# A change to a kernel

A Trainium2 kernel in Tile. Each change is traced through the code before it is run; then its result is given, and at the end why.

## The inputs

From the reference program:

~~~python
D_MODEL = 1024
BATCH = 1
SEQ = 256
DEPTH = 2
N_META = 16
BLK = 128
PAD = BLK - N_META
ROPE_THETA = 10000.0
EPS = 1e-6
NEG = -1e30
FOX_HEADS = 8
FOX_DH = 64
MLA_HEADS = 8
MLA_NOPE = 64
MLA_ROPE = 32
MLA_V = 64
MLA_QLORA = 384
MLA_KVLORA = 256
SWA_HEADS = 8
SWA_KV_HEADS = 2
SWA_DH = 64
WINDOW = 128
BRANCH_W = 512
N_BRANCH = 3
SPLIT_SIZES = (
    FOX_HEADS * FOX_DH, FOX_HEADS * FOX_DH, FOX_HEADS * FOX_DH, FOX_HEADS, BRANCH_W,
    MLA_QLORA, MLA_KVLORA, MLA_ROPE, BRANCH_W,
    SWA_HEADS * SWA_DH, SWA_KV_HEADS * SWA_DH, SWA_KV_HEADS * SWA_DH, BRANCH_W,
    N_BRANCH * D_MODEL,
)
N_IN = sum(SPLIT_SIZES)
MIX_W = D_MODEL // 4
N_BRANCH_2 = 4
CHUNK = 64
ROPE_BASE = 10000.0
CONV_K = 4
RET_HEADS = 4
RET_DK = MIX_W // RET_HEADS
RET_DV = MIX_W // RET_HEADS
SSD_HEADS = 4
SSD_P = MIX_W // SSD_HEADS
SSD_N = 128
SSD_GROUPS = 2
SSD_CONV_CH = MIX_W + 2 * SSD_GROUPS * SSD_N
GLA_HEADS = 4
GLA_DK = MIX_W // (2 * GLA_HEADS)
GLA_DV = MIX_W // GLA_HEADS
def setup_inputs(seed=0):
    out = dict(first_inputs(seed))
    for name, value in second_inputs(seed + 1).items():
        if name != "x":
            out[name + "_2"] = value
    return out
def setup_inputs(seed=0):
    import zlib
    import numpy as np
    out = dict(_drawn_inputs(seed))
    spreads = {}
    factors = {'norm_g': 3.106,
     'g_cq': 8.0,
     'g_ckv': 6.299,
     'sinks': 5.607,
     'ret_norm_g_2': 20.437,
     'ssd_conv_b_2': 3.099,
     'ssd_norm_g_2': 11.948,
     'gla_b_alpha_2': 3.5,
     'gla_norm_g_2': 21.0,
     'ml_conv_b_2': 7.532,
     'ml_b_i_2': 64.0,
     'ml_norm_g_2': 22.315,
     'final_norm_g_2': 7.742,
     'ffn_norm_g_2': 6.651}
    for name, (base, spread) in spreads.items():
        noise = np.random.default_rng([zlib.crc32(name.encode()), seed]).standard_normal(out[name].shape)
        drawn = base * np.exp(spread * noise) if base else spread * noise
        out[name] = jnp.asarray(drawn.astype(out[name].dtype))
    for name, factor in factors.items():
        out[name] = (out[name] * factor).astype(out[name].dtype)
    return out
~~~

## The kernel

This version passes the check below. Parts that the changes do not touch are left out, as marked.

~~~python
import itertools
import math
from contextlib import ExitStack
import numpy as np
import concourse.bass as bass
import concourse.tile as tile
from concourse import mybir
F32 = mybir.dt.float32
F32R = mybir.dt.float32r
BF = mybir.dt.bfloat16
U8 = mybir.dt.uint8
I32 = mybir.dt.int32
AF = mybir.ActivationFunctionType
OP = mybir.AluOpType
AX = mybir.AxisListType
PSUM = bass.MemoryType.PSUM
P = 128
D = 1024
S = 256
NM = 16
T1 = S + NM
# ... lines 22 to 32 left out
def shape_tables():
    p = np.arange(P)
    pos = np.arange(T1, dtype=np.float32)
    t = {}
    t["ident"] = np.eye(P)
# ... lines 38 to 45 left out
    inv = np.float32(10000.0) ** (-np.arange(32, dtype=np.float32) / np.float32(32))
    ang = inv[p % 32][:, None] * pos[None, :]
    t["cos"], t["sin"] = np.cos(ang), np.sin(ang)
    inv = np.float32(10000.0) ** (-np.arange(16, dtype=np.float32) / np.float32(16))
    ang = inv[p % 16][:, None] * pos[None, :]
    sign = np.where(p % 32 < 16, -1.0, 1.0)[:, None]
    t["mcos"], t["msin"] = np.cos(ang), np.sin(ang) * sign
# ... lines 53 to 58 stand in the diff
    t["trit"] = np.where(p[None, :] < p[:, None], NEG, 0.0)
    dec = np.zeros((P, 4, 384))
    rel = np.arange(S)[None, :] - p[:, None]
    for h in range(4):
        g = np.log1p(-np.float32(2.0) ** np.float32(-5.0 - h)).astype(np.float32)
        full = np.where(rel >= 0, np.exp(np.maximum(rel, 0).astype(np.float32) * g), 0.0) * 0.125
        dec[:, h, :256] = full
# ... lines 66 to 76 left out
    for n, b in enumerate(LEVELS):
        i = p[p % (2 * b) >= b][None, :]
        lev[:, n] = (j // (2 * b) == i // (2 * b)) & (j % (2 * b) < b)
    t["lev"] = np.concatenate([lev.reshape(P, -1), np.eye(P)], axis=1)
    two = {k: np.ascontiguousarray(v, dtype=np.float32) for k, v in t.items()}
    return one, two
ONE, TWO = shape_tables()
def offsets(tables):
    at, n = {}, 0
    for k, v in tables.items():
        at[k] = (n, n + v.shape[1])
        n += v.shape[1]
    return at, n
AT1, N1 = offsets(ONE)
AT2, N2 = offsets(TWO)
class Rows:
    def __init__(self, raw=None, hi=None, lo=None):
# ... lines 94 to 99 stand in the diff
    def __getitem__(self, key):
        k = key[1]
        return self.parts[k // self.per][(key[0], k % self.per) + tuple(key[2:])]
class Columns:
    def __init__(self, parts):
        self.parts = parts
    def __getitem__(self, key):
        return self.parts[key[2].start // P][key[0], key[1]]
class Kernel:
    def __init__(self, ctx, tc, aps, dump=None):
        self.tc, self.nc, self.a, self.dump, self.ctx = tc, tc.nc, aps, dump or {}, ctx
        self.last = {}
        self.spare = []
        self.ahead = None
        self.held = None
    def in_order(self, out, ins):
        name = out.tensor.name
        prev = self.last.get(name)
        if prev is not None:
            self.tc.add_manual_dep(ins.ins, prev, mybir.DependencyInfo(
                mybir.DependencyClass.NoSync, mybir.DependencyReason.DATA), reason="bank order")
        self.last[name] = ins.ins.name
# ... lines 122 to 124 left out
    def matmul(self, out, lhsT, rhs, start, stop):
        ins = self.nc.tensor.matmul(out, lhsT, rhs, start=start, stop=stop)
        self.in_order(out, ins)
        return ins
    def transpose(self, out, in_, identity):
        self.in_order(out, self.nc.tensor.transpose(out, in_, identity))
    def pool(self, ctx, name, bufs=1, **kw):
# ... lines 132 to 135 left out
        pool, tag, bufs = self.ring, "wraw", self.raw_bufs
# ... lines 137 to 142 left out
        return [self.ring.tile([P, 1024], F32R, tag=t, name=t, bufs=self.hl_bufs) for t in ("whi", "wlo")]
    def weights(self, parts, shape, split=None, by_column=False):
        return self.split_weights(*self.load(parts, shape), shape, SPLIT if split is None else split, by_column)
    def load(self, parts, shape, raw=None):
# ... lines 147 to 149 left out
        if raw is None:
            raw = self.raw_tile()
        rv = raw[:, :n].rearrange(pat, **dims)
        for sl, ap in parts:
            nc.sync.dma_start(sl(rv) if callable(sl) else rv[sl], ap)
        return raw, rv
# ... lines 156 to 159 left out
    def split_weights(self, raw, rv, shape, split, by_column=False, per=None):
        nc = self.nc
        if not split:
            return Rows(rv)
        row = int(np.prod(shape[1:]))
        if by_column:
            parts = []
            for c in range(row // P):
                hi, lo = [t[:, :shape[0] * P].rearrange("p (k n) -> p k n", n=P) for t in self.part_tiles()]
                w = rv[:, :, c * P:c * P + P]
                ins = nc.scalar.activation(hi, w, AF.Copy)
# ... lines 171 to 173 left out
                nc.vector.tensor_tensor(lo, w, hi, op=OP.subtract)
                parts.append(Rows(None, hi, lo))
# ... lines 176 to 178 left out
        for k0 in range(0, shape[0], per):
            n = min(per, shape[0] - k0)
            c0, m = k0 * row, n * row
            hi, lo = self.part_tiles()
            self.last_split = nc.scalar.activation(hi[:, :m], raw[:, c0:c0 + m], AF.Copy)
            nc.vector.tensor_tensor(lo[:, :m], raw[:, c0:c0 + m], hi[:, :m], op=OP.subtract)
            pat, dims = self.view([n] + list(shape[1:]))
            parts.append(Rows(None, hi[:, :m].rearrange(pat, **dims), lo[:, :m].rearrange(pat, **dims)))
        return Blocks(parts, per)
    def mm(self, ps, pairs, first=True, last=True):
        ops = []
        for w, x in pairs:
            if w.hi is not None and x.hi is not None:
                ops += [(w.hi, x.hi), (w.hi, x.lo), (w.lo, x.hi)]
            else:
                ops.append((w.raw, x.raw))
        for i, (l, r) in enumerate(ops):
            self.matmul(ps, l, r, start=first and i == 0, stop=last and i == len(ops) - 1)
    def feat(self, ps, w, c, x, t0, t1, n):
        self.mm(ps, [(w[:, k, c], x[:, k, t0:t1]) for k in range(n)])
# ... lines 199 to 214 left out
        nc.vector.tensor_tensor(rows.lo[key], t, rows.hi[key], op=OP.subtract)
# ... lines 216 to 224 left out
    def rstd(self, pool, srcs, n, t, tag="rs", keep=None, acc=None):
# ... lines 226 to 228 left out
        ps = self.psum("y", 1)
        self.matmul(ps[:, :t], self.ones, acc, start=True, stop=True)
        rs = (keep or pool).tile([P, t], F32, tag=tag, name=tag)
        nc.scalar.activation(rs, ps[:, :t], AF.Ln, bias=self.eps, scale=1.0 / n)
        nc.scalar.activation(rs, rs, AF.Exp, scale=-0.5)
# ... lines 234 to 238 left out
    def next(self, k):
        if self.ahead:
            pool, _, h, srcs, gain, t = self.ahead
# ... lines 242 to 247 left out
    def scaled_rows(self, rows, srcs, gain, ks=range(8)):
        nc = self.nc
        for k in ks:
            s = srcs[k]
            if rows.hi is None:
                nc.vector.tensor_scalar(rows.raw[:, k], s, gain(k), None, op0=OP.mult)
                continue
            self.last_row = nc.scalar.activation(rows.hi[:, k], s, AF.Copy, scale=gain(k))
            nc.vector.scalar_tensor_tensor(rows.lo[:, k], s, gain(k), rows.hi[:, k], op0=OP.mult, op1=OP.subtract)
    def norm(self, pool, rows, srcs, gain, t, tag="rs"):
        rs = self.rstd(pool, srcs, P * len(srcs), t, tag=tag)
        for k, s in enumerate(srcs):
# ... lines 260 to 262 left out
    def bf_parts(self, pool, dst, src, rest, n, t):
        nc = self.nc
        mid = pool.tile([8, t], BF, tag="mid", name="mid")
        nc.scalar.copy(dst[0:n], src)
        nc.vector.tensor_tensor(rest, src, dst[0:n], op=OP.subtract)
        nc.scalar.copy(mid[:n], rest)
        nc.scalar.copy(dst[32:32 + n], rest)
        nc.vector.tensor_tensor(rest, rest, mid[:n], op=OP.subtract)
        nc.scalar.copy(dst[64:64 + n], rest)
    def minus(self, hd, m):
        return self.pick[:, hd:hd + 1].to_broadcast([72, m])
    def psum(self, tag, bufs=2):
        return self.ps.tile([P, 512], F32, tag=tag, name="ps_" + tag, bufs=self.mmb if tag == "mm" else bufs)
    def pmm(self):
        if self.spare:
            tag = self.spare.pop(0)
            if tag != "mm":
                return self.psum(tag)
        return self.psum("mm", self.mmb)
    def gain(self, name, l=0):
        t, base, per = self.vec[name]
        return lambda k: t[:, base + l * per + k:base + l * per + k + 1]
    def neg_softplus(self, pool, z, shape, parts=slice(None), tag="lsp"):
# ... lines 286 to 288 left out
        nc.scalar.activation(e[parts], e[parts], AF.Exp, scale=-1.0)
        nc.scalar.activation(e[parts], e[parts], AF.Ln, bias=self.one[parts])
# ... lines 291 to 294 left out
    def run(self):
# ... lines 296 to 298 left out
        self.ring = self.pool(ctx, "ring")
        self.ps = self.pool(ctx, "ps", space=PSUM)
        self.raw_bufs, self.hl_bufs, self.mmb = 4, 4, 3
        self.turn, self.lent, self.more, self.lender = 0, 0, 0, None
        self.xT = self.per.tile([P, 8, T1], F32, name="xT")
# ... lines 304 to 309 left out
        self.ident = self.per.tile([P, P], F32, name="ident")
        nc.sync.dma_start(self.ident, a["tab1"][:, slice(*AT1["ident"])])
        mixing = ctx.enter_context(ExitStack())
        self.mid = self.pool(mixing, "mid")
        with ExitStack() as c1:
# ... lines 315 to 321 left out
            self.vector_cols(VEC_0, self.vector_rows(VEC_0, nc.scalar, "mg", 1))
            for k in range(8):
                pt = self.psum("pt")
                ks = slice(k * P, (k + 1) * P)
                self.transpose(pt[:, 0:NM], min_[:, ks], self.ident[:NM, :NM])
                self.transpose(pt[:, NM:NM + P], xin[:, 0, ks], self.ident)
                self.transpose(pt[:, NM + P:T1], xin[:, 1, ks], self.ident)
# ... lines 329 to 346 stand in the diff
            self.fcum = self.b1.tile([72, T1], BF, name="fcum")
            nc.gpsimd.memset(self.pick, 0.0)
            nc.gpsimd.memset(self.fcum, 0.0)
            for r in (0, 32, 64):
                nc.gpsimd.tensor_scalar(self.pick[r:r + 8], self.ident[r:r + 8, r:r + 8], -1.0, None, op0=OP.mult)
# ... lines 352 to 366 stand in the diff
                self.hybrid(l)
                if l == 0:
                    self.out_dump("b1_0", self.xT)
            self.out_dump("b1_1", self.xT)
        self.x = [self.xT[:, k, NM:] for k in range(8)]
        lend = ctx.enter_context(ExitStack())
# ... lines 373 to 405 left out
    def vector_rows(self, group, queue, tag, bufs):
        a = self.a
        rows = self.b1.tile([P, P], F32, tag=tag, name="vrows", bufs=bufs)
        base = 0
        for name, r in group:
            ap = a[name]
            pat = ("(k p) -> k p", "l (k p) -> (l k) p", "l i (k p) -> (l i k) p")[len(ap.shape) - 1]
            queue.dma_start(rows[base:base + r], ap.rearrange(pat, p=P))
            base += r
        return rows
    def vector_cols(self, group, rows):
        nc, base = self.nc, 0
        cols = self.per.tile([P, sum(r for _, r in group)], F32, name="vcols_" + group[0][0])
        for name, r in group:
            self.vec[name] = (cols, base, r if name == "final_g" else r // 2)
            base += r
        pt = self.psum("pt")
        self.transpose(pt[:, :base], rows[:base, :], self.ident[:base, :base])
        nc.vector.tensor_copy(cols[:, :base], pt[:, :base])
    def small_vectors(self):
# ... lines 426 to 437 left out
        sk = self.sinks = self.per.tile([P, 2, 8], F32, name="sinks")
        s = a["sinks"]
        nc.gpsimd.dma_start(sk, bass.AP(tensor=s.tensor, offset=s.offset, ap=[[0, P], [8, 2], [1, 8]]))
        self.nsinks = self.per.tile([P, 2, 8], F32, name="nsinks")
        nc.gpsimd.tensor_scalar(self.nsinks, sk, -1.0, None, op0=OP.mult)
        return rows
    def hybrid(self, l):
        nc, a, b1, tab = self.nc, self.a, self.b1, self.tab
        T = T1
        q0 = 0 if l == 0 else NM
        TQ = T - q0
        qs = slice(q0, T)
# ... lines 450 to 453 left out
        first = cols(0)
# ... lines 455 to 459 left out
        self.spare = ["mm"] * 3 + ["S", "S", "pt", "pt"]
        def put(out, ps, scale=None, t0=0):
            r = rs[:out.shape[0], t0:T]
            if scale is None:
                nc.vector.tensor_tensor(out, ps, r, op=OP.mult)
            else:
                nc.vector.scalar_tensor_tensor(out, ps, scale, r, op0=OP.mult, op1=OP.mult)
        ident = self.ident
# ... lines 468 to 482 left out
        raw = self.raw_tile()
        rv = raw[:, :n].rearrange("p (k n) -> p k n", k=8)
        nc.gpsimd.memset(rv[:, :, 8:64], 0.0)
        for dst, src, m in ((0, 1536, 8), (64, 2696, 32), (96, 2712, 16), (112, 2696, 16)):
            nc.sync.dma_start(rv[:, :, dst:dst + m], win[:, :, src:src + m])
        w = self.split_weights(raw, rv, [8, P], SPLIT)
        ps = self.pmm()
        self.feat(ps[:, :T], w, slice(0, P), h, 0, T, 8)
        zf = b1.tile([8, T], F32, tag="rx", name="zf", bufs=2)
        put(zf, ps[0:8, :T])
        nc.scalar.activation(zf, zf, AF.Identity, bias=self.foxb[:, l:l + 1])
        kr1 = b1.tile([P, T], F32, tag="r1", name="kr1")
        kr2 = b1.tile([P, T], F32, tag="r2", name="kr2")
        rx = b1.tile([P, T], F32, tag="rx", name="rx", bufs=2)
        nc.vector.tensor_tensor(rx[64:96], tab["mcos"][64:96], rs[64:96], op=OP.mult)
        nc.vector.tensor_tensor(rx[96:128], tab["msin"][96:128], rs[96:128], op=OP.mult)
        nc.vector.tensor_tensor(kr1[64:96], ps[64:96, :T], rx[64:96], op=OP.mult)
        nc.vector.tensor_tensor(kr2[64:96], ps[96:128, :T], rx[96:128], op=OP.mult)
        krt = b1.tile([P, T], F32, tag="krt", name="krt")
        nc.vector.tensor_tensor(krt[64:96], kr1[64:96], kr2[64:96], op=OP.add)
        vt = b1.tile([P, 4, T], F32, tag="tmp4", name="vt", bufs=1)
        for b in range(2):
            w = cols(1024 + 256 * b)
            for c in range(2):
                ps = self.pmm()
                self.feat(ps[:, :T], w, col(c), h, 0, T, 8)
                put(vt[:, 2 * b + c, :], ps[:, :T])
        va, va16 = self.values(vt, 4)
# ... lines 511 to 514 left out
        nc.vector.tensor_tensor_scan(cum, self.ones[0:8, 0:1].to_broadcast([8, T]), lf, 0.0, op0=OP.mult, op1=OP.add)
# ... lines 516 to 519 left out
        for c in range(3):
            ps = self.pmm()
            self.feat(ps[:, :TQ], w[c // 2], col(c % 2), h, q0, T, 8)
            put(craw[:, c, qs], ps[:, :TQ], None, q0)
# ... lines 524 to 533 left out
        self.norm(b1, cq, [craw[:, c, qs] for c in range(3)], self.gain("g_cq", l), TQ)
        def zproj(c0, name, perm=False):
            z = b1.tile([P, 4, T], F32, tag="z", name=name, bufs=2)
            for b in range(2):
                w = self.paired(win, c0, b) if perm else cols(c0 + 256 * b)
                for c in range(2):
                    ps = self.pmm()
                    self.feat(ps[:, :TQ], w, col(c), h, q0, T, 8)
                    zc = z[:, 2 * b + c, qs]
# ... lines 543 to 546 left out
        ckv = self.act_rows(b1, "ckv", 2, T)
        self.norm(b1, ckv, [craw2[:, c, :] for c in range(2)], self.gain("g_ckv", l), T)
        def fox_bias(ps, hd, m, c0, c1, last):
            self.matmul(ps, self.minus(hd, m), fcum[:, c0:c1], start=False, stop=last)
        pair = lambda hd: (hd // 2, 64 * (hd % 2))
        ya = self.attention(
            l, lambda hd, t0, t1: qa[64 * (hd % 2):64 * (hd % 2) + 64, hd // 2, t0:t1],
            lambda hd, t0, t1: ka[64 * (hd % 2):64 * (hd % 2) + 64, hd // 2, t0:t1],
            va, va16, lambda hd: slice(hd * 64, hd * 64 + 64), za, pair, extra=fox_bias)
        merged = b1.tile([P, 8, T], F32, tag="mg", name="merged")
        for _ in self.branch(l, 0, ya, h, merged, win, q0, put):
            pass
        scale = 96 ** -0.5
# ... lines 560 to 562 left out
        for b in range(2):
# ... lines 564 to 572 left out
            for c in range(4):
                ps = self.pmm()
                self.mm(ps[:, :TQ], [(w[:, k, col(c)], cq[:, k, :]) for k in range(3)])
                if c < 2:
                    for i in range(2):
                        nc.scalar.activation(qb[0:64, 4 * b + 2 * c + i, qs], ps[64 * i:64 * i + 64, :TQ], AF.Copy, scale=scale)
                else:
                    r = b1.tile([P, T], F32, tag="r1" if c == 2 else "r2", name="r")
                    nc.vector.scalar_tensor_tensor(r[:, :TQ], ps[:, :TQ], scale, tab["mcos" if c == 2 else "msin"][:, qs],
                                                   op0=OP.mult, op1=OP.mult)
                    new.append(r)
            for i in range(4):
                r = slice(32 * i, 32 * i + 32)
                nc.vector.tensor_tensor(qb[64:96, 4 * b + i, qs], new[0][r, :TQ], new[1][r, :TQ], op=OP.add)
        wukv = a["w_ukv"][l].rearrange("(k p) (h m n) -> p k m h n", p=P, h=8, m=2)
        parts = [(lambda r, k=k, m=m: r[:, k, m, :].rearrange("p (h n) -> p h n", h=8), wukv[:, k, m])
                 for k in range(2) for m in range(2)]
        wkn = self.weights(parts, [2, 2, 512])
        for c in range(4):
            ps = self.pmm()
            self.mm(ps[:, :T], [(wkn[:, k, 0, col(c)], ckv[:, k, :]) for k in range(2)])
            nc.scalar.copy(kb[0:64, 2 * c, :], ps[0:64, :T])
# ... lines 595 to 609 stand in the diff
            l, lambda hd, t0, t1: qb[:, hd, t0:t1], lambda hd, t0, t1: kb[:, hd, t0:t1],
            vb, vb16, lambda hd: slice(hd * 64, hd * 64 + 64), zb, pair)
        for _ in self.branch(l, 1, yb, h, merged, win, q0, put):
            pass
        qc = b1.tile([P, 4, T], F32, tag="q4", name="qc")
        kc = b1.tile([P, T], F32, tag="krt", name="kc")
        vt = b1.tile([P, 4, T], F32, tag="tmp4", name="vt", bufs=1)
        for b in range(2):
            w = self.paired(win, 3240, b)
            for c in range(2):
                ps = self.pmm()
                self.feat(ps[:, :TQ], w, col(c), h, q0, T, 8)
                self.rope64(b1, qc[:, 2 * b + c, qs], lambda o, ps=ps: put(o, ps[:, :TQ], 0.125, q0), q0, TQ)
        w = cols(3752)
        ps = self.pmm()
        self.feat(ps[:, :T], w, col(0), h, 0, T, 8)
        self.rope64(b1, kc, lambda o, ps=ps: put(o, ps[:, :T]), 0, T)
        ps = self.pmm()
        self.feat(ps[:, :T], w, col(1), h, 0, T, 8)
        put(vt[:, 0, :], ps[:, :T])
        vc, vc16 = self.values(vt, 1)
        zc = zproj(4008, "zc", perm=True)
        yc = self.attention(
            l, lambda hd, t0, t1: qc[64 * (hd // 4):64 * (hd // 4) + 64, hd % 4, t0:t1],
            lambda hd, t0, t1: kc[64 * (hd // 4):64 * (hd // 4) + 64, t0:t1],
            vc, vc16, lambda hd: slice(64 * (hd // 4), 64 * (hd // 4) + 64), zc,
            lambda hd: (hd % 4, 64 * (hd // 4)), window=True)
        third = self.branch(l, 2, yc, h, merged, win, q0, put)
        for _ in itertools.islice(third, 3):
            pass
        if l:
            t, f, _ = self.vec["final_g"]
            m = self.vec["mix_norm_g_2"][1]
            nc.vector.tensor_tensor(self.both, t[:, f:f + 8], t[:, m:m + 8], op=OP.mult)
        mr = Rows(None, *[b1.tile([P, 8, T], F32R, tag=t, name="mr") for t in (("hh", "hl") if l else ("b8a", "b8b"))])
        for k in range(4):
            self.copy_rows(mr, (slice(None), k, slice(0, TQ)), merged[:, k, qs])
        for _ in third:
            pass
        for k in range(4, 8):
            done = self.copy_rows(mr, (slice(None), k, slice(0, TQ)), merged[:, k, qs])
# ... lines 651 to 653 left out
        for b in range(4):
# ... lines 655 to 657 left out
            for c in range(2):
                ps = self.pmm()
                self.feat(ps[:, :TQ], w, col(c), mr, 0, TQ, 8)
                x = self.xT[:, 2 * b + c, qs]
                nc.vector.scalar_tensor_tensor(x, ps[:, :TQ], 0.5, x, op0=OP.mult, op1=OP.add)
                self.next(2 * b + c)
    def copy_rows(self, rows, key, src):
        nc = self.nc
        if rows.hi is None:
            nc.vector.tensor_copy(rows.raw[key], src)
        else:
            nc.scalar.activation(rows.hi[key], src, AF.Copy)
            return nc.vector.tensor_tensor(rows.lo[key], src, rows.hi[key], op=OP.subtract)
    def paired(self, win, c0, b):
        parts = []
        for c in range(2):
            for s in range(2):
                o = c0 + 64 * (2 * b + c + 4 * s)
                parts.append(((slice(None), slice(None), slice(128 * c + 64 * s, 128 * c + 64 * s + 64)),
                              win[:, :, o:o + 64]))
        return self.weights(parts, [8, 256], by_column=True)
    def rope64(self, pool, out, put, t0, n):
        nc, tab = self.nc, self.tab
        x = pool.tile([P, T1], F32, tag="rx", name="rx", bufs=2)
        put(x[:, :n])
        rp = self.psum("pt")
        self.matmul(rp[:, :n], tab["rot"], x[:, :n], start=True, stop=True)
        r1 = pool.tile([P, T1], F32, tag="r1", name="r1")
        r2 = pool.tile([P, T1], F32, tag="r2", name="r2")
        nc.vector.tensor_tensor(r1[:, :n], x[:, :n], tab["cos"][:, t0:t0 + n], op=OP.mult)
        nc.vector.tensor_tensor(r2[:, :n], rp[:, :n], tab["sin"][:, t0:t0 + n], op=OP.mult)
        nc.vector.tensor_tensor(out, r1[:, :n], r2[:, :n], op=OP.add)
# ... lines 690 to 709 stand in the diff
        q0 = 0 if meta else NM
        TQ = T1 - q0
# ... lines 712 to 732 stand in the diff
                if window:
                    nc.vector.tensor_tensor(n2, n2, nsk[:NM, sl], op=OP.min)
                nc.vector.tensor_tensor(p2, p2, n2[:, :, None].to_broadcast([NM, 4, NM]), op=OP.add)
                if window:
                    nc.vector.tensor_tensor(n2, n2, sk[:NM, sl], op=OP.add)
            nc.scalar.activation(pm, pm, AF.Exp)
            sums = b1.tile([NM, 2, 4], F32, tag="msum", name="msum")
            nc.vector.tensor_reduce(sums, pm, axis=AX.X, op=OP.add)
            if window:
# ... lines 742 to 823 stand in the diff
    def branch(self, l, n, y, h, merged, win, q0, put):
        nc, a, b1 = self.nc, self.a, self.b1
        TQ = T1 - q0
        qs = slice(q0, T1)
        wb = a["w_branch"][l, n]
        def gates(d0):
            c = 4520 + 1024 * n + d0
            gate = self.weights([((slice(None),), win[:, :, c:c + 256])], [8, 256], by_column=True)
            out = []
            for i in range(2):
                ps = self.pmm()
                self.feat(ps[:, :TQ], gate, slice(P * i, P * i + P), h, q0, T1, 8)
                th = b1.tile([P, T1], F32, tag="th", name="th", bufs=8)[:, :TQ]
                put(th, ps[:, :TQ], None, q0)
                nc.scalar.activation(th, th, AF.Tanh, scale=0.5)
                out.append(th)
            return out
        ahead = [gates(d) for d in range(0, 256 * 3, 256)]
        for d0 in range(0, D, 256):
            if d0 + 256 * 3 < D:
                ahead.append(gates(d0 + 256 * 3))
            ths = ahead.pop(0)
            if n < 2:
                parts = [((slice(None),), wb.rearrange("(c p) d -> p c d", p=P)[:, :, d0:d0 + 256])]
            else:
                parts = [((slice(64 * s, 64 * s + 64),),
                          wb.rearrange("(s c p) d -> s p c d", s=2, p=64)[s, :, :, d0:d0 + 256]) for s in range(2)]
            w = self.weights(parts, [4, 256])
            for i, th in enumerate(ths):
                ps = self.pmm()
                self.mm(ps[:, :TQ], [(w[:, c, P * i:P * i + P], y[:, c, :]) for c in range(4)])
                mg = merged[:, d0 // P + i, qs]
# ... lines 856 to 861 left out
    def tables2(self):
        nc, a, b2 = self.nc, self.a, self.c2
        tab = self.tab
        for k, (s, e) in AT2.items():
            if k == "lev":
                continue
            if k in ("iota", "before", "lt"):
                tab[k] = self.per.tile([P, e - s], F32, name="t_" + k)
            else:
                tab[k] = b2.tile([P, e - s], F32, name="t_" + k)
# ... lines 872 to 892 left out
    def mixers(self, l, early_done, finish):
        nc, a, b2, tab = self.nc, self.a, self.b2, self.tab
        ident = self.ident
# ... lines 896 to 899 left out
        pairs = lambda ap: ap.rearrange("p (c t) -> p c t", c=2)
        self.spare = ["mm"] * 3 + ["S", "S", "pt", "pt"]
# ... lines 902 to 907 left out
        def tokens(c0):
            w = cols(c0, False)
            ps = self.pmm()
            for t in range(2):
                self.mm(ps[:, S * t:S * t + S], [(h[:, k, col(t)], w[:, k, :]) for k in range(8)])
            return ps
        def put(out, ps, scale=None):
            if scale is None:
                nc.vector.tensor_tensor(out, pairs(ps), rsp, op=OP.mult)
            else:
                nc.vector.scalar_tensor_tensor(out, pairs(ps), scale, rsp, op0=OP.mult, op1=OP.mult)
        def put_tokens(out, ps):
            for t in range(2):
                nc.scalar.activation(out[:, t], ps[:, S * t:S * t + S], AF.Copy, scale=rst[:, t:t + 1])
        def go(steps, n=None):
            for _ in itertools.islice(steps, n):
# ... lines 924 to 932 left out
        raw = self.raw_tile()
        rv = raw[:, :n].rearrange("p (k n) -> p k n", k=8)
        nc.gpsimd.memset(raw[:, :n], 0.0)
        for dst, src, m in ((0, 2820, 16), (32, 2048, 4), (64, 3860, 4), (96, 3864, 4)):
# ... lines 937 to 942 left out
        before = [two(1280)]
# ... lines 944 to 967 left out
        ps = narrow
        zt = be.tile([P, S], F32, tag="zt", name="zt")
        nc.vector.tensor_tensor(zt, ps[:, :S], rs, op=OP.mult)
        nc.scalar.activation(zt, zt, AF.Identity, bias=self.sv[:, l:l + 1])
        sp = self.neg_softplus(be, zt, [P, S])
        zr = self.zrow
        small = be.tile([P, 4], F32, tag="small", name="small")
        na = small[:, 2:3]
# ... lines 976 to 1007 left out
        def gate(c0, func, scale=1.0):
# ... lines 1009 to 1014 left out
        def ret_in():
            for c0 in (0, 256):
# ... lines 1017 to 1022 left out
                t1 = be.tile([P, 2, S], F32, tag="hsq", name="t1")
# ... lines 1024 to 1074 left out
        pt = self.psum("pt")
# ... lines 1076 to 1115 left out
        ps = tokens(3348)
# ... lines 1117 to 1132 left out
        pt = self.psum("pt")
# ... lines 1134 to 1147 left out
        for hd in range(4):
# ... lines 1149 to 1169 left out
        nc.vector.tensor_tensor(den, den, pairs(gps), op=OP.max)
# ... lines 1171 to 1174 left out
        def branch(n, y, ahead=0):
# ... lines 1176 to 1186 left out
            for b in range(4):
                if b % 2 == 0:
                    wb = self.weights([((slice(None),), wd[:, :, S * b:S * b + 512])], [2, 512])
# ... lines 1190 to 1206 left out
        for hd in range(4):
# ... lines 1208 to 1219 left out
        third, first = branch(3, y_ml), branch(0, y_ret)
        gv = be.tile([P, 2, S], F32, tag="vtok", name="gv", bufs=2)
        w = cols(2052)
        ps = self.pmm()
# ... lines 1224 to 1229 left out
        for i, _ in enumerate(self.gla(l, zt, gqk)):
            go(itertools.chain(third, first), i in (2, 3, 5, 6))
        ops = self.psum("y", 1)
        for hd in range(4):
# ... lines 1234 to 1274 left out
        nc, b2, be = self.nc, self.b2, self.be
        of = o.rearrange("p c t -> p (c t)")
        sq = be.tile([P, 512], F32, tag="hsq", name="hsq")
        nc.scalar.activation(sq, of, AF.Square)
        ps = self.psum("y", 1)
        self.matmul(ps, self.tab["blk64"], sq, start=True, stop=True)
        rs = be.tile([P, 512], F32, tag="hrs", name="hrs")
        nc.scalar.activation(rs, ps, AF.Ln, bias=self.eps, scale=1.0 / 64)
        nc.scalar.activation(rs, rs, AF.Exp, scale=-0.5)
        if half:
            nc.vector.tensor_scalar(gate, gate, 1.0, 0.5, op0=OP.add, op1=OP.mult)
        nc.vector.tensor_tensor(of, of, rs, op=OP.mult)
# ... lines 1287 to 1292 left out
    def gla(self, l, zt, gqk):
        nc, a, be, tab = self.nc, self.a, self.be, self.tab
# ... lines 1295 to 1299 left out
        ps = self.psum("pt")
# ... lines 1301 to 1320 left out
        heads = [(hd, slice(32 * hd, 32 * hd + 32)) for hd in range(4)]
# ... lines 1322 to 1325 left out
        for hd, r in heads:
# ... lines 1327 to 1330 left out
        for hd, r in heads:
# ... lines 1332 to 1352 left out
    def ffn(self):
        nc, a, b2 = self.nc, self.a, self.ff
        pairs = lambda ap: ap.rearrange("p (c t) -> p c t", c=2)
# ... lines 1356 to 1363 left out
        for b in range(11):
            cs = slice(256 * b, 256 * b + 256)
# ... lines 1366 to 1432 left out
    def moe(self):
        nc, tc, a, b3, tab = self.nc, self.tc, self.a, self.b3, self.tab
        ident = self.ident
# ... lines 1436 to 1442 left out
        for i, (tag, bufs) in room.items():
# ... lines 1444 to 1459 left out
        nc.vector.tensor_reduce(sel, gt, axis=AX.X, op=OP.add)
        nc.vector.tensor_scalar(sel, sel, 1.5, None, op0=OP.is_lt)
        ps = self.psum("S")
# ... lines 1463 to 1482 left out
        ps = self.psum("y", 1)
        for t in range(2):
            last = self.matmul(ps[:, t:t + 1], self.sumsq[:, col(t)], self.ones[:, 0:1], start=True, stop=True)
            self.after(last, placed)
        self.after(nc.scalar.activation(rst[:, :, 0], ps[:, 0:2], AF.Ln, bias=self.eps, scale=1.0 / D), got)
        nc.scalar.activation(rst, rst, AF.Exp, scale=-0.5)
# ... lines 1489 to 1494 left out
        nc.vector.tensor_reduce(mx, lg, axis=AX.X, op=OP.max)
# ... lines 1496 to 1499 left out
        nc.vector.tensor_reduce(mx, gw, axis=AX.X, op=OP.add)
# ... lines 1501 to 1528 left out
    def dispatch(self, e0, base):
        def first():
            self.slots(e0, base)
            self.gather((0,))
        def last():
# ... lines 1534 to 1538 left out
        nc, b3, tab = self.nc, self.b3, self.tab
# ... lines 1540 to 1565 left out
        pt = self.psum("pt")
# ... lines 1567 to 1572 left out
        ps = self.psum("pt")
# ... lines 1574 to 1602 left out
    def expert(self, e, blocks, base):
        nc, b3 = self.nc, self.b3
        ident = self.ident
# ... lines 1606 to 1617 left out
        def step():
# ... lines 1619 to 1622 left out
        yp = [None, None]
        def add(half, f, n, wt, at):
            yp[half] = yp[half] or self.psum("S")
            self.mm(yp[half], [(gT[(f + i) // 8][:, (f + i) % 8, :], wt[:, i, at:at + 512]) for i in range(n)],
                    first=f == 0, last=f + n == 22)
# ... lines 1628 to 1698 left out
    def squares(self, half):
# ... lines 1700 to 1703 left out
        for t in range(2):
            sq = b3.tile([P, 512], F32, tag="g", name="sq")
            nc.scalar.activation(sq, self.xt[t][:, 512 * half:512 * half + 512], AF.Square,
                                 accum_out=self.ss[:, t, half:half + 1])
# ... lines 1708 to 1746 left out
~~~

## The check

Each version is built for the chip and then run in the instruction-level simulator with its race detector on. The run must end, and the outputs must be finite and agree with the reference within bounds. A version can fail by a data race, a semaphore race, a deadlock, NaN or inf, wrong values, a read of memory that it has not written, or a refusal by the build. The simulator fills memory that was never written with NaN and refuses most reads of bytes that still belong to an earlier tile. Tile gives a tile its slot at its first write; tiles of one tag take their slots in the order in which the code first writes them, while other ready work may be reordered; a deadlock over slots is found when the kernel is built. The race detector takes semaphore waits and drains, with what follows from them, as order. Queue order serves between TensorE's matmuls and transposes, except in the row-tile case below; on another engine it does not order a compute instruction's write after an earlier compute instruction's read, whatever the distance. It also counts as data races, when nothing orders them, two engines on one PSUM bank and 32-partition quadrant, reads included; two matmuls from different row tiles of one tiling mode into one bank and quadrant; and two Pool instructions in which different Q7 cores both read or both write the same 16 partitions, the cores being counted from each operand's start partition. A wait on an engine's compute instruction covers its earlier compute instructions. Most reads of SBUF or PSUM bytes last written under another tensor's name are refused, padding included.

## Change 1, to the kernel above

~~~diff
--- before.py
+++ after.py
@@ -53,6 +53,7 @@
     t["tri"] = np.where(p[None, :] > p[:, None], NEG, 0.0)
     t["strict"] = np.where(p[None, :] <= p[:, None], NEG, 0.0)
     t["near"] = np.where(np.arange(NM)[None, :] <= p[:, None] - 112, NEG, 0.0)
+    t["pairs"] = p[:, None] // NM % 2 == p[None, :] // 64
     one = {k: np.ascontiguousarray(v, dtype=np.float32) for k, v in t.items()}
     t = {}
     t["lt"] = p[:, None] < p[None, :]
@@ -94,6 +95,8 @@
         self.raw, self.hi, self.lo = raw, hi, lo
     def __getitem__(self, key):
         return Rows(*[None if t is None else t[key] for t in (self.raw, self.hi, self.lo)])
+    def flat(self):
+        return Rows(*[None if t is None else t.rearrange("p a b -> p (a b)") for t in (self.raw, self.hi, self.lo)])
 class Blocks:
     def __init__(self, parts, per):
         self.parts, self.per = parts, per
@@ -329,18 +332,25 @@
                 (nc.vector.tensor_copy if k % 2 else nc.scalar.copy)(self.xT[:, k, :], pt[:, :T1])
             rows = self.small_vectors()
             tab = self.tab = {}
-            m0, m1 = AT1["tri"][0], AT1["near"][1]
+            m0, m1 = AT1["strict"][0], AT1["near"][1]
             masks = self.b1.tile([P, m1 - m0], F32, tag="b8b", name="masks")
             nc.gpsimd.dma_start(masks[:, :m1 - m0], a["tab1"][:, m0:m1])
             for k, (s, e) in AT1.items():
                 if k == "ident":
                     continue
-                if k in ("tri", "strict", "near"):
+                if k in ("strict", "near"):
                     tab[k] = masks[:, s - m0:e - m0]
                     continue
-                pool = self.b1 if k in ("mcos", "msin") else self.mid
-                tab[k] = pool.tile([P, e - s], F32, name="t_" + k)
-                nc.gpsimd.dma_start(tab[k], a["tab1"][:, s:e])
+                if k == "tri":
+                    self.mask = self.b1.tile([P, T1], F32, name="t_mask")
+                    nc.gpsimd.memset(self.mask[:, :T1 - P], 0.0)
+                    tab[k] = self.mask[:, T1 - P:]
+                    nc.gpsimd.dma_start(tab[k], a["tab1"][:, s:e])
+                    continue
+                n = 64 if k == "pairs" else P
+                pool = self.b1 if k in ("mcos", "msin", "pairs") else self.mid
+                tab[k] = pool.tile([P, e - s], F32, name="t_" + k)[:n]
+                nc.gpsimd.dma_start(tab[k], a["tab1"][:n, s:e])
             self.identb = self.mid.tile([P, P], BF, name="identb")
             nc.gpsimd.tensor_copy(self.identb, self.ident)
             self.pick = self.mid.tile([72, 8], BF, name="pick")
@@ -352,15 +362,10 @@
             tri16 = self.b1.tile([NM, NM], F32, name="tri16")
             nc.gpsimd.tensor_copy(tri16, tab["tri"][:NM, :NM])
             tab["tri16"] = tri16
-            for k in ("tri", "strict", "near"):
+            for k in ("strict", "near"):
                 b = self.b1.tile([P, ONE[k].shape[1]], BF, name="m_" + k)
                 nc.gpsimd.tensor_copy(b, tab[k])
                 tab[k] = b
-            self.pz = []
-            for i in range(2):
-                z = self.b1.tile([64, 256], F32, name=f"pz{i}")
-                nc.gpsimd.memset(z, 0.0)
-                self.pz.append(z)
             self.late = [(VEC_A, rows[0]), (VEC_B, rows[1])]
             self.both = self.mid.tile([P, 8], F32, name="both")
             for l in range(2):
@@ -595,15 +600,16 @@
             nc.vector.tensor_copy(kb[0:64, 2 * c + 1, :], ps[64:128, :T])
         nc.scalar.copy(kb[64:96], krt[64:96, None, :].to_broadcast([32, 8, T]))
         vb = b1.tile([P, 2, 512], F32, tag="vab", name="vb", bufs=1)
-        vb16 = b1.tile([64, 512], F32, tag="v16", name="vb16", bufs=1)
-        nc.gpsimd.memset(vb16, 0.0)
         for i, (t0, t1) in enumerate(((0, NM), (NM, NM + P), (NM + P, T))):
             ps = self.pmm()
-            self.mm(ps[:t1 - t0, :], [(ckv[:, k, t0:t1], wkn[:, k, 1, :]) for k in range(2)])
             if i == 0:
-                nc.scalar.copy(vb16[0:NM], ps[:NM])
-                nc.vector.tensor_copy(vb16[32:32 + NM], ps[:NM])
+                four = Rows(None, *[b1.tile([P, 2, 4, NM], F32R, tag="p", name="four", bufs=2) for _ in range(2)])
+                for dst, src in ((four.hi, ckv.hi), (four.lo, ckv.lo)):
+                    nc.scalar.copy(dst, src[:, :, None, 0:NM].to_broadcast([P, 2, 4, NM]))
+                self.mm(ps[:64, :], [(four[:, k].flat(), wkn[:, k, 1, :]) for k in range(2)])
+                vb16 = self.meta_values(ps, 4)
             else:
+                self.mm(ps[:t1 - t0, :], [(ckv[:, k, t0:t1], wkn[:, k, 1, :]) for k in range(2)])
                 (nc.scalar.copy if i == 1 else nc.vector.tensor_copy)(vb[:, i - 1, :], ps)
         zb = zproj(2728, "zb")
         yb = self.attention(
@@ -690,20 +696,24 @@
     def values(self, vt, n):
         nc, b1, ident = self.nc, self.b1, self.ident
         v = b1.tile([P, 2, 512], F32, tag="vab", name="v", bufs=1)
-        v16 = b1.tile([64, 512], F32, tag="v16", name="v16", bufs=1)
-        nc.gpsimd.memset(v16, 0.0)
         m = n * P
-        for i, (t0, t1) in enumerate(((NM, NM + P), (NM + P, T1), (0, NM))):
+        for i, (t0, t1) in enumerate(((NM, NM + P), (NM + P, T1))):
             pt = self.psum("pt")
             for c in range(n):
-                self.transpose(pt[:t1 - t0, c * P:c * P + P], vt[:, c, t0:t1], ident)
-            if i < 2:
-                (nc.scalar.copy if i else nc.vector.tensor_copy)(v[:, i, :m], pt[:, :m])
-            else:
-                nc.scalar.copy(v16[0:NM, :m], pt[:NM, :m])
-                nc.vector.tensor_copy(v16[32:32 + NM, :m], pt[:NM, :m])
-        return v, v16
-    def attention(self, l, qf, kf, v, v16, vcol, z, place, extra=None, window=False):
+                self.transpose(pt[:, c * P:c * P + P], vt[:, c, t0:t1], ident)
+            (nc.scalar.copy if i else nc.vector.tensor_copy)(v[:, i, :m], pt[:, :m])
+        four = b1.tile([P, n, 4, NM], F32, tag="rx", name="four", bufs=2)
+        nc.scalar.copy(four, vt[:, 0:n, None, 0:NM].to_broadcast([P, n, 4, NM]))
+        pt = self.psum("pt")
+        for c in range(n):
+            self.transpose(pt[:64, c * P:c * P + P], four[:, c].rearrange("p r k -> p (r k)"), ident)
+        return v, self.meta_values(pt, n)
+    def meta_values(self, ps, n):
+        vm = self.b1.tile([64, 512], F32, tag="v16", name="vm", bufs=1)
+        three = lambda ap: ap[:64, :n * P].rearrange("p (c d) -> p c d", d=P)
+        self.nc.vector.tensor_tensor(three(vm), three(ps), self.tab["pairs"][:, None, :].to_broadcast([64, n, P]), op=OP.mult)
+        return vm
+    def attention(self, l, qf, kf, v, vm, vcol, z, place, extra=None, window=False):
         nc, b1, tab = self.nc, self.b1, self.tab
         ib, ident = self.identb, self.ident
         meta = l == 0
@@ -712,21 +722,25 @@
         A, B = (NM, NM + P), (NM + P, T1)
         y = self.act_rows(b1, "y", 4, TQ)
         sk, nsk = self.sinks[:, l, :], self.nsinks[:, l, :]
+        by_tile = {}
+        for hd in range(8):
+            by_tile.setdefault(place(hd)[0], []).append(hd)
+        step = by_tile[0][1] - by_tile[0][0]
+        vmt = lambda r, t: vm[r:r + 32, 0:P] if window else vm[r:r + 32, t * P:t * P + P]
         if meta:
             sm = [self.psum("S") for _ in range(2)]
-            for hd in range(8):
-                par, c = place(hd)[1] // 64, place(hd)[0]
-                o = sm[par][:NM, c * NM:c * NM + NM]
-                self.matmul(o, qf(hd, 0, NM), kf(hd, 0, NM), start=True, stop=not extra)
-                if extra:
-                    extra(o, hd, NM, 0, NM, True)
+            for t, heads in by_tile.items():
+                for par, hd in enumerate(heads):
+                    o = sm[par][:NM, t * NM:t * NM + NM]
+                    self.matmul(o, qf(hd, 0, NM), kf(hd, 0, NM), start=True, stop=not extra)
+                    if extra:
+                        extra(o, hd, NM, 0, NM, True)
             nm = b1.tile([NM, 2, 4], F32, tag="mnm", name="mnm")
             pm = b1.tile([NM, 2, 4, NM], F32, tag="p", name="mpm", bufs=2)
-            heads = [[hd for c in range(4) for hd in range(8) if place(hd) == (c, 64 * par)] for par in range(2)]
-            step = heads[0][1] - heads[0][0]
             for par in range(2):
                 s3 = sm[par][:NM, :64].rearrange("p (h k) -> p h k", h=4)
-                sl = slice(heads[par][0], heads[par][3] + 1, step)
+                first, last = by_tile[0][par], by_tile[3][par]
+                sl = slice(first, last + 1, (last - first) // 3)
                 n2, p2 = nm[:, par], pm[:, par]
                 nc.vector.tensor_tensor(p2, s3, tab["tri16"][:, None, :].to_broadcast([NM, 4, NM]), op=OP.add)
                 nc.vector.tensor_reduce(n2, p2, axis=AX.X, op=OP.max, negate=True)
@@ -742,82 +756,77 @@
                 nc.scalar.activation(nm, nm, AF.Exp)
                 nc.vector.tensor_tensor(sums, sums, nm, op=OP.add)
             nc.vector.reciprocal(sums, sums)
-            nc.vector.tensor_tensor(pm, pm, sums[:, :, :, None].to_broadcast([NM, 2, 4, NM]), op=OP.mult)
+            po = b1.tile([NM, 4, 2 * NM], F32, tag="p", name="mpo", bufs=2)
+            nc.vector.tensor_tensor(po.rearrange("p h (s k) -> p s h k", s=2), pm,
+                                    sums[:, :, :, None].to_broadcast([NM, 2, 4, NM]), op=OP.mult)
             pt = self.psum("pt")
-            for par in range(2):
-                for c in range(4):
-                    o = (4 * par + c) * NM
-                    self.transpose(pt[:NM, o:o + NM], pm[:, par, c, :], ident[:NM, :NM])
-            pmt = b1.tile([NM, P], F32, tag="pT", name="mpt", bufs=2)
-            nc.vector.tensor_copy(pmt, pt[:NM, :P])
-        by_tile = {}
-        for hd in range(8):
-            by_tile.setdefault(place(hd)[0], []).append(hd)
+            for t in range(4):
+                self.transpose(pt[:32, t * NM:t * NM + NM], po[:, t], ident[:NM, :NM])
+            pmt = b1.tile([32, 64], F32, tag="pT", name="mpt", bufs=2)
+            nc.vector.tensor_copy(pmt, pt[:32, :64])
+        wb = 256 if window else 272
+        b0 = NM if window else 0
+        groups = ((slice(0, 144), A, 0, 144), (slice(144, 144 + wb), B, b0, T1))
         for t, heads in by_tile.items():
+            sp = [self.psum("S") for _ in heads]
+            for n, (cs, qs, k0, k1) in enumerate(groups):
+                for i, hd in enumerate(heads):
+                    self.matmul(sp[i][:, cs], qf(hd, *qs), kf(hd, k0, k1), start=True, stop=not (extra or window))
+                for i, hd in enumerate(heads):
+                    if extra:
+                        extra(sp[i][:, cs], hd, P, k0, k1, True)
+                    if window:
+                        o = sp[i][:, 144:144 + P] if n else sp[i][:, 0:NM]
+                        self.matmul(o, ib, tab["strict" if n else "near"], start=False, stop=True)
+            p = b1.tile([P, 2, 416], F32, tag="p", name="p", bufs=2)
+            nm = b1.tile([P, 2, 2], F32, tag="nm", name="nm", bufs=3)
+            sums = b1.tile([P, 2, 2], F32, tag="sums", name="sums", bufs=3)
+            for i, hd in enumerate(heads):
+                for n, (cs, _, k0, k1) in enumerate(groups):
+                    nc.vector.tensor_tensor_reduce(
+                        p[:, i, cs], sp[i][:, cs], self.mask[:, T1 - (k1 - k0):], -1.0,
+                        nsk[:, hd:hd + 1] if window else 3e38, OP.add, OP.min, nm[:, i, n:n + 1])
+            for i, hd in enumerate(heads):
+                for n, (cs, _, k0, k1) in enumerate(groups):
+                    nc.scalar.activation(p[:, i, cs], p[:, i, cs], AF.Exp, scale=-1.0, bias=nm[:, i, n:n + 1],
+                                         accum_out=sums[:, i, n:n + 1])
+            if window:
+                es = b1.tile([P, 2, 2], F32, tag="es", name="es", bufs=2)
+                nc.vector.tensor_tensor(es, nm, sk[:, heads[0]:heads[1] + 1:step, None].to_broadcast([P, 2, 2]), op=OP.add)
+                nc.scalar.activation(es, es, AF.Exp)
+                nc.vector.tensor_tensor(sums, sums, es, op=OP.add)
+            nc.vector.reciprocal(sums, sums)
+            na = 1 if window else 2
+            pm2 = b1.tile([P, na, 2, NM], F32, tag="pm", name="pm", bufs=2)
+            src = p[:, :, 0:144 * na].rearrange("p i (n k) -> p n i k", n=na)[:, :, :, 0:NM]
+            rc = sums.rearrange("p i n -> p n i")[:, 0:na, :, None].to_broadcast([P, na, 2, NM])
+            nc.vector.tensor_tensor(pm2, src, rc, op=OP.mult)
+            for i, hd in enumerate(heads):
+                for n in range(2):
+                    a, b = (NM, 144) if n == 0 else (144 + wb - 2 * P, 144 + wb)
+                    nc.vector.tensor_scalar(p[:, i, a:b], p[:, i, a:b], sums[:, i, n:n + 1], None, op0=OP.mult)
+            pT, pts = [], []
+            for i, hd in enumerate(heads):
+                pt = self.psum("pt")
+                for c, k in enumerate((NM, 144 + wb - 2 * P, 144 + wb - P)):
+                    self.transpose(pt[:, c * P:c * P + P], p[:, i, k:k + P], ident)
+                if i:
+                    self.transpose(pt[:32 * na, 384:512], pm2.rearrange("p n i k -> p (n i k)"), ident)
+                tile_ = b1.tile([P, 384], F32, tag="pT", name="pT", bufs=2)
+                nc.scalar.copy(tile_, pt[:, 0:384])
+                pT.append(tile_)
+            pmT = b1.tile([64, P], F32, tag="pmT", name="pmT", bufs=1)
+            nc.vector.tensor_copy(pmT[:32 * na], pt[:32 * na, 384:512])
             yp = self.psum("y", 1)
-            for hd in heads:
-                base = place(hd)[1]
-                yo = yp[base:base + 64]
-                if meta:
-                    o = (base // 16 + t) * NM
-                    self.matmul(yo[:, 0:NM], v16[0:NM, vcol(hd)], pmt[:, o:o + NM],
-                                     start=True, stop=True)
-                wb = 256 if window else 272
-                b0 = NM if window else 0
-                sp = self.psum("S")
-                sa, sb = sp[:, 0:144], sp[:, 144:144 + wb]
-                self.matmul(sa, qf(hd, *A), kf(hd, 0, 144), start=True, stop=False)
-                if extra:
-                    extra(sa, hd, P, 0, 144, False)
-                if window:
-                    self.matmul(sa[:, 0:NM], ib, tab["near"], start=False, stop=False)
-                self.matmul(sa[:, NM:], ib, tab["tri"], start=False, stop=True)
-                self.matmul(sb, qf(hd, *B), kf(hd, b0, T1), start=True, stop=False)
-                if extra:
-                    extra(sb, hd, P, b0, T1, False)
-                if window:
-                    self.matmul(sb[:, 0:P], ib, tab["strict"], start=False, stop=False)
-                self.matmul(sb[:, wb - P:], ib, tab["tri"], start=False, stop=True)
-                nm = b1.tile([P, 2], F32, tag="nm", name="nm", bufs=3)
-                nc.vector.tensor_reduce(nm[:, 0:1], sa, axis=AX.X, op=OP.max, negate=True)
-                nc.vector.tensor_reduce(nm[:, 1:2], sb, axis=AX.X, op=OP.max, negate=True)
-                if window:
-                    nc.vector.tensor_scalar(nm, nm, nsk[:, hd:hd + 1], None, op0=OP.min)
-                p = b1.tile([P, 448], F32, tag="p", name="p", bufs=2)
-                sums = b1.tile([P, 4], F32, tag="sums", name="sums", bufs=3)
-                nc.gpsimd.memset(p[:, 0:64], 0.0)
-                pa = p[:, 64:448]
-                ea = b1.tile([P, 416], F32, tag="ea", name="ea", bufs=2)
-                nc.scalar.activation(ea[:, 0:144], sa, AF.Exp, bias=nm[:, 0:1], accum_out=sums[:, 0:1])
-                nc.scalar.activation(ea[:, 144:144 + wb], sb, AF.Exp, bias=nm[:, 1:2], accum_out=sums[:, 1:2])
-                if window:
-                    nc.scalar.activation(sums[:, 2:4], nm, AF.Exp, bias=sk[:, hd:hd + 1])
-                    nc.vector.tensor_tensor(sums[:, 0:2], sums[:, 0:2], sums[:, 2:4], op=OP.add)
-                nc.vector.reciprocal(sums[:, 0:2], sums[:, 0:2])
-                ra, rb = sums[:, 0:1], sums[:, 1:2]
-                nc.vector.tensor_scalar(p[:, 0:NM], ea[:, 0:NM], ra, None, op0=OP.mult)
-                nc.vector.tensor_scalar(pa[:, 0:P], ea[:, NM:144], ra, None, op0=OP.mult)
-                if not window:
-                    nc.vector.tensor_scalar(p[:, 32:32 + NM], ea[:, 144:144 + NM], rb, None, op0=OP.mult)
-                nc.vector.tensor_scalar(pa[:, P:384], ea[:, 144 + wb - 256:144 + wb], rb, None, op0=OP.mult)
-                pt = self.psum("pt")
-                for c in range(3):
-                    self.transpose(pt[:, c * P:c * P + P], pa[:, c * P:c * P + P], ident)
-                m16 = 32 if window else 64
-                self.transpose(pt[:m16, 384:512], p[:, 0:m16], ident)
-                pT = b1.tile([P, 384], F32, tag="pT", name="pT", bufs=2)
-                nc.scalar.copy(pT, pt[:, 0:384])
-                pz = self.pz[hd % 2]
-                nc.vector.tensor_copy(pz[0:32, 0:P], pt[0:32, 384:512])
-                if not window:
-                    nc.vector.tensor_copy(pz[32:64, P:256], pt[32:64, 384:512])
-                vc = vcol(hd)
-                self.matmul(yo[:, NM:T1], v[:, 0, vc], pT[:, 0:256], start=True, stop=False)
-                self.matmul(yo[:, NM + P:T1], v[:, 1, vc], pT[:, 256:384], start=False, stop=False)
-                if window:
-                    self.matmul(yo[:, NM:NM + P], v16[0:32, vc], pz[0:32, 0:P], start=False, stop=True)
-                else:
-                    self.matmul(yo[:, NM:T1], v16[:, vc], pz, start=False, stop=True)
+            if meta:
+                self.matmul(yp[:, 0:NM], vmt(0, t), pmt[:, t * NM:t * NM + NM], start=True, stop=True)
+            for i, hd in enumerate(heads):
+                self.matmul(yp[64 * i:64 * i + 64, NM:T1], v[:, 0, vcol(hd)], pT[i][:, 0:256], start=True, stop=False)
+            self.matmul(yp[:, NM:NM + P], vmt(0, t), pmT[0:32], start=False, stop=False)
+            for i, hd in enumerate(heads):
+                self.matmul(yp[64 * i:64 * i + 64, NM + P:T1], v[:, 1, vcol(hd)], pT[i][:, 256:384], start=False, stop=window)
+            if not window:
+                self.matmul(yp[:, NM + P:T1], vmt(32, t), pmT[32:64], start=False, stop=True)
             self.fill(b1, y, (slice(None), t), [P, TQ], lambda o, t=t, yp=yp: nc.vector.tensor_tensor(
                 o, yp[:, q0:T1], z[:, t, q0:T1], op=OP.mult))
         return y
~~~

### Trace

1. The diff, hunk by hunk.
 - Tables: adds `pairs` [128,128], of which 64 rows are loaded.
 - `Rows.flat` merges two free dims.
 - Setup: `tri` moves from `masks` into `self.mask` [128,272] F32. The bf16 `tri` and `self.pz` go.
 - MLA values: `four` (two tiles, tag `p`, bufs 2), a matmul into `ps[:64]`, then `meta_values`.
 - `values`: `four` in tag `rx`, 64-row transposes in `pt`, then `vm` in tag `v16`.
 - `attention`, meta part: score loop by tile; `po` in tag `p`; `pmt` [32,64] in tag `pT`, bufs 2.
 - `attention`, main loop: a pair of heads is handled together, with two `S` banks, `p` [128,2,416], new tags `es`, `pm`, `pmT`, two `pT` tiles, and one `yp` bank.

2. Tables and masks. `pairs` row p has ones where `p // 16 % 2` equals column // 64. Rows 0-15 and 32-47 select columns 0-63, and rows 16-31 and 48-63 select 64-127. `strict` and `near` are adjacent, so `masks` still covers them. `self.mask[:, :144]` is memset and columns 144-271 are loaded, so all 272 columns are written. For n = 0, width 144, `self.mask[:, T1 - (k1 - k0):]` starts at 128: 16 zeros, then `tri`. Width 272 starts at 0; the window's 256 starts at 16, giving 128 zeros and then `tri`. Each mask fits its keys.

3. Space. Per partition the growth is `t_mask` 1088, `t_pairs` 512, `p` 2×(3328−1792) = 3072, `pm` 2×256 = 512, `pmT` 512 and `es` about 64: 5760 bytes. Removed are `pz` 2048, `ea` 3328 and bf16 `m_tri` 256: 5632. The net is about +128 bytes. `four` in `rx` is 1024 bytes against 1088. The pool total cannot be formed from the printed lines, and the growth is small.

4. Meta values. `four` repeats the 16 meta columns four times, so the 64 output rows are four copies of the meta values. Multiplying by `pairs` leaves block r with head r mod 2's columns. The `three(ps)` operand is PSUM and `pairs` is SBUF, so only one tensor input is from PSUM. `vt[:, 0:n, None, 0:NM]` was written by `put`. For window n = 1, only `vm[:, 0:128]` is written, and `vmt` reads `0:P` there. This holds.

5. Score matmuls in `S`. For n = 0 both heads start and finish columns 0-143 before n = 1 issues `start=True` on columns from 144. The Trainium skill's PSUM page says a first matmul clears written-bits over the whole bank and not data, so the second group must not begin inside the first. It does not: `in_order` chains each bank's writes. Heads 0 and 1 use different banks, so the row tiles at partitions 0 and 64 do not meet in one bank. In the window case columns 16-143 never see a `stop`. That page also says the last flag has no observable effect on hardware, so there the sum is still readable.

6. Softmax values. Taking the reduce arguments as scale −1 and initial value, `p` becomes −(s + mask) and `nm` its minimum, clipped by −sink for the window. `activation(..., scale=-1.0, bias=nm)` is then exp(s − max), with masked entries exp(−1e30) = 0. `es` is exp(nm + sink). `pm2` takes columns 0-15 of each group, at 0 and 144, times the reciprocals. For the window `na = 1`, so 32 columns are used. The later scaling touches columns 16-143 and the last 256, all written. The values agree.

7. Slots of `S`, `pt` and `p`. `S` has two banks and the loop needs two. `sm` frees its two after the `tri16` adds. `pt` needs two per tile, with `pmT` read from the second. Tag `p` receives `mpm`, `mpo`, then each tile's `p`; `mpm` dies at the write of `po`, and `po` dies at the four transposes. No cycle here.

8. Slots of `pT`. Question: how many tiles of this two-slot tag are live together in layer 0? The meta block writes `pmt = b1.tile([32, 64], F32, tag="pT", name="mpt", bufs=2)`. It is read by `self.matmul(yp[:, 0:NM], vmt(0, t), pmt[:, t * NM:t * NM + NM], ...)` in every trip t = 0, 1, 2, 3. Its slot is therefore held until the matmul of t = 3.
 In trip t = 0 the loop writes `tile_` for i = 0 and then for i = 1, both with `tag="pT", bufs=2`.
 - `pmt` takes slot 0.
 - `pT[0]` takes slot 1.
 - `pT[1]` needs a third slot, and must wait for `pmt` or `pT[0]` to be released.

9. Can `pT[0]` be released first? Its readers are the matmul with `pT[i][:, 0:256]` and the one with `pT[i][:, 256:384]`. The issue order into `yp` is: meta with `pmt`; `pT[0]` first part; `pT[1]` first part; `pmT`; `pT[0]` second part; `pT[1]` second part; without the window, `pmT` again. `in_order` adds a dependency from each matmul to the previous one on `yp`. So the second read of `pT[0]` comes after the first read of `pT[1]`, which needs `pT[1]` written, which needs the slot. The cycle closes on itself.

10. Can `pmt` be released first? That needs the `yp` matmul of t = 3. `yp` is `self.psum("y", 1)`, a single bank, so the t = 3 tile waits for `yp` of t = 0 to be evacuated by `fill`, which waits for its matmuls with `pT[1]`. Also, the `pT` tiles of t = 3 are first written after those of t = 0. Neither release can happen. In the old code each head used one `pT` tile and finished with it before the next, so `pmt` plus one fitted two slots. In layer 1 `meta` is false and two slots would do, but layer 0 is built as well. No left-out line changes `bufs` in these two explicit calls.

11. Remaining place: `yp` matmuls. `vmt(0, t)` with `pmT[0:32]` and `vmt(32, t)` with `pmT[32:64]` have K = 32 at partitions 0 and 32. They are different row tiles of one mode, writing one bank and the same quadrants (columns NM:NM+P and NM+P:T1). The skill's PSUM page warns that such row tiles can collide. `in_order` is only a NoSync edge, with full-height matmuls between them. That is a possible bank race in the two non-window branches, met only when the program runs.

12. Ranking. The slot cycle of `pT` in layer 0's first attention call is certain on every schedule and is found at build. The possible row-tile race in `yp` would come later, at simulation. The forecast is that the build stops on a deadlock: three live `pT` tiles (`pmt`, `pT[0]`, `pT[1]`) in two slots.

Verdict before the run: it deadlocks (chance of passing: 4 in 100).

### Result

The version deadlocked.

~~~text
DeadlockException: Deadlock detected!
Tile ps_y_1180 (needed by I-1181, InstMatmult from kernel.py::129) is waiting for a slot of tag 'y' of pool 'ps' (bufs=1); all of that tag's slots are held by ps_y_1125.
Tile pT_1121 (needed by I-1122, InstTensorCopy from kernel.py::816) is waiting for a slot of tag 'pT' (without tag= or offset=, a tile's tag is its name) of pool 'b1' (bufs=2); all of that tag's slots are held by mpt_1080, pT_1114.
Tile ps_pt_1171 (needed by I-1172, InstMatmult from kernel.py::133) is waiting for a slot of tag 'pt' of pool 'ps' (bufs=2); all of that tag's slots are held by ps_pt_1116, ps_pt_1165.
Tile p_1257 (needed by I-1260, InstCustomDveAnt from kernel.py::786) is waiting for a slot of tag 'p' (without tag= or offset=, a tile's tag is its name) of pool 'b1' (bufs=2); all of that tag's slots are held by p_1147, p_1202.
Tile whi_1718 (needed by I-1720, InstActivation from kernel.py::186) is waiting for a slot of tag 'whi' (without tag= or offset=, a tile's tag is its name) of pool 'ring' (bufs=4); all of that tag's slots are held by whi_1569, whi_1603, whi_1637, whi_1671.
Tile wraw_1996 (needed by I-1997, InstDMACopy from kernel.py::157) is waiting for a slot of tag 'wraw' (without tag= or offset=, a tile's tag is its name) of pool 'ring' (bufs=4); all of that tag's slots are held by wraw_1705, wraw_1778, wraw_1851, wraw_1932.
If the tiles on a line above must be live at the same time, raise bufs= for their tag or give some of them another tag.
  line 1751, in kernel: with tile.TileContext(nc) as tc:
~~~

## Trying a fix

Steps 8 to 10 found this: pT_1121 waits while mpt_1080 and pT_1114 hold both slots, and ps_y_1180 waits behind ps_y_1125. The meta tile needs its own tag, 256 bytes; `pm` with one buffer gives the same 256 back, against a third `pT` buffer's 1536.

~~~diff
--- before.py
+++ after.py
@@ -763,5 +763,5 @@
             for t in range(4):
                 self.transpose(pt[:32, t * NM:t * NM + NM], po[:, t], ident[:NM, :NM])
-            pmt = b1.tile([32, 64], F32, tag="pT", name="mpt", bufs=2)
+            pmt = b1.tile([32, 64], F32, tag="mpt", name="mpt", bufs=1)
             nc.vector.tensor_copy(pmt, pt[:32, :64])
         wb = 256 if window else 272
@@ -798,5 +798,5 @@
             nc.vector.reciprocal(sums, sums)
             na = 1 if window else 2
-            pm2 = b1.tile([P, na, 2, NM], F32, tag="pm", name="pm", bufs=2)
+            pm2 = b1.tile([P, na, 2, NM], F32, tag="pm", name="pm", bufs=1)
             src = p[:, :, 0:144 * na].rearrange("p i (n k) -> p n i k", n=na)[:, :, :, 0:NM]
             rc = sums.rearrange("p i n -> p n i")[:, 0:na, :, None].to_broadcast([P, na, 2, NM])
~~~

With `mpt` apart, `pT` holds exactly the pair of one trip, so `yp` can finish and be released. A later `pm` waits only for the preceding transpose, which needs nothing from it. Space is unchanged from the failing version, whose total is unprinted. The remaining doubt is what the deadlock hid: the K = 32 row tiles in one `yp` bank, though full-height matmuls stand between them, and values in later attention calls. Chance of passing: 66 in 100.

The patched version failed with a data race.

~~~text
PsumBankConflict: PSUM bank conflict (core 0): PE WRITE(ps_y_1125) and the earlier PE WRITE(ps_y_1125) both use PSUM bank 2, partitions 0-31, and nothing orders them: the earlier instruction is PE instruction #681 and engine PE is only synchronized with PE instructions through #672. PSUM collision: two Tensor Engine matmuls from different row tiles (stationary operands at SBUF partitions 0 and 32, tiling mode 32x128) write the same PSUM bank quadrant (partitions 0-127 and 0-127) without ordering. The PE array runs different row tiles of one tiling mode concurrently; on trn2 this is NRT error 1004 (PSUM_COLLISION) at 4 or more fp32 columns per matmul and silently wrong sums at 1-2 columns. Order the two with a semaphore wait, or put them on different banks. (neuron-cc's scheduler fences such pairs, in a pass concourse does not run; Tile serializes the accesses to each PSUM bank.)
[cut]
~~~

### A second try, on top of the first

The slot fault is gone and one it hid shows, which step 11 had as possible. The message, cut at its end, names two PE writes of ps_y_1125, stationary operands at SBUF partitions 0 and 32, mode 32x128; the PE is synchronized only through #672, the earlier is #681. They are `vmt(0, t)`, used with `pmt` and `pmT[0:32]`, and `vmt(32, t)` with `pmT[32:64]`. The change put both groups' meta probabilities in one transpose, so group B's land on rows 32 to 63; matmuls between them order nothing here. Both must use row tile 0. `vm` rows 0 to 31 equal rows 32 to 63, and the first head's `pt` has columns 384 to 511 free for B's transpose. Two successive one-slot `pmT` tiles keep the space.

~~~diff
--- before.py
+++ after.py
@@ -811,11 +811,12 @@
                 for c, k in enumerate((NM, 144 + wb - 2 * P, 144 + wb - P)):
                     self.transpose(pt[:, c * P:c * P + P], p[:, i, k:k + P], ident)
-                if i:
-                    self.transpose(pt[:32 * na, 384:512], pm2.rearrange("p n i k -> p (n i k)"), ident)
+                if i or not window:
+                    self.transpose(pt[:32, 384:512], pm2[:, 1 - i].rearrange("p i k -> p (i k)"), ident)
+                pts.append(pt)
                 tile_ = b1.tile([P, 384], F32, tag="pT", name="pT", bufs=2)
                 nc.scalar.copy(tile_, pt[:, 0:384])
                 pT.append(tile_)
-            pmT = b1.tile([64, P], F32, tag="pmT", name="pmT", bufs=1)
-            nc.vector.tensor_copy(pmT[:32 * na], pt[:32 * na, 384:512])
+            pmT = b1.tile([32, P], F32, tag="pmT", name="pmT", bufs=1)
+            nc.vector.tensor_copy(pmT, pts[1][:32, 384:512])
             yp = self.psum("y", 1)
             if meta:
@@ -823,9 +824,11 @@
             for i, hd in enumerate(heads):
                 self.matmul(yp[64 * i:64 * i + 64, NM:T1], v[:, 0, vcol(hd)], pT[i][:, 0:256], start=True, stop=False)
-            self.matmul(yp[:, NM:NM + P], vmt(0, t), pmT[0:32], start=False, stop=False)
+            self.matmul(yp[:, NM:NM + P], vmt(0, t), pmT, start=False, stop=False)
             for i, hd in enumerate(heads):
                 self.matmul(yp[64 * i:64 * i + 64, NM + P:T1], v[:, 1, vcol(hd)], pT[i][:, 256:384], start=False, stop=window)
             if not window:
-                self.matmul(yp[:, NM + P:T1], vmt(32, t), pmT[32:64], start=False, stop=True)
+                pmB = b1.tile([32, P], F32, tag="pmT", name="pmB", bufs=1)
+                nc.vector.tensor_copy(pmB, pts[0][:32, 384:512])
+                self.matmul(yp[:, NM + P:T1], vmt(0, t), pmB, start=False, stop=True)
             self.fill(b1, y, (slice(None), t), [P, TQ], lambda o, t=t, yp=yp: nc.vector.tensor_tensor(
                 o, yp[:, q0:T1], z[:, t, q0:T1], op=OP.mult))
~~~

Every 32-row stationary operand for `yp` now starts at partition 0, so no pair from different row tiles is left there. `pmB` waits for the matmul that reads `pmT`, and the first `pt` is held until its copy; both releases stand earlier in the code than what needs them, so no slot cycle should arise. Space is unchanged. What remains is a fault in a later attention call or in left-out lines that the race hid. Chance of passing: 80 in 100.

The patched version passed the check.

The pass confirms that two slots of `pT` and one row tile in `yp` suffice; the patched version was not run on a chip. The patch cures both faults. It gives up overlap: one `pm` buffer serves successive trips, and `pmB` waits for the matmul on `pmT`. No run tested the `pm` hunk alone. "Both must use row tile 0" is too strong: the message also offers a semaphore wait or different banks. The single transpose was not new with the change: the old code also put group B's meta probabilities on rows 32 to 63, but read them with one 64-row matmul that started at partition 0. Rows 32 to 63 of `vm` are now unread.

## Why change 1 failed

By the deadlock message, tiles of one tag that must be live together need a slot each. Before the change `pmt` shared `pT` too, but each head finished with one `pT` before the next.

The second rule is the check's: queue order does not serve across row tiles of one tiling mode that write one bank and quadrant, and the run shows that for the check full-height matmuls in between do not supply it. The old meta blocks all started at partition 0, so no such pair existed.

On a chip. The build stops while the instructions are being ordered, so no program exists and nothing reaches a chip.

The trace in hindsight. Steps 8 to 10 decided the first fault: they counted the live tiles against the slots and ruled out both releases.

Step 11 named the second before any run, as a possible race in the non-window calls, and rightly gave a NoSync edge and the full-height matmuls no credit as order. The first try's forecast leaned on those matmuls, and its run showed that they do not help.

Step 6 took the argument meaning of `tensor_tensor_reduce` on trust, and step 3 could not form the pool total. The pass bears both out: the values agree and the tiles fit, with the space total that the failing version had.

To carry over. When a loop body is changed to keep two tiles of a tag live instead of one, count every other tile of that tag that stays live across the loop, such as one made before it and read in each trip, against `bufs`. When matmuls of under 128 rows and of one tiling mode share a PSUM bank and quadrant, compare the start partitions of their operands too: queue order does not serve across row tiles.
